# A change to a kernel

A Trainium2 kernel in Tile. Each change is traced through the code before it is run; then its result is given, and at the end why.

## The inputs

From the reference program:

~~~python
D_MODEL = 1024
BATCH = 1
SEQ = 2048
DEPTH = 1
N_MIXERS = 2
N_MEM = 256
MEM_HEADS = 4
MEM_HD = 64
SB_HEADS = 12
SB_HD = 64
SB_BLOCK = 128
HG_HEADS = 6
HG_DK = 128
HG_DV = 128
HG_CHUNK = 64
D_FF = 4 * D_MODEL
D_MIX = SB_HEADS * SB_HD + MEM_HEADS * MEM_HD
SB_PROJ = 3 * SB_HEADS * SB_HD + MEM_HEADS * MEM_HD
HG_PROJ = 2 * HG_HEADS * HG_DK + 2 * HG_HEADS * HG_DV + MEM_HEADS * MEM_HD
N_LAYERS_A = (DEPTH + N_MIXERS - 1) // N_MIXERS
N_LAYERS_B = (DEPTH + N_MIXERS - 2) // N_MIXERS
DN_ALPHA = (2 * DEPTH) ** 0.25
DN_BETA = (8 * DEPTH) ** -0.25
LN_EPS = 1e-5
RMS_EPS = 1e-6
kernel_name = "hybrid_stickbreak_hgrn2_memxattn_deepnorm"
_drawn_inputs = setup_inputs
def setup_inputs(seed: int = 0) -> dict:
    key = jax.random.key(seed)
    ks = jax.random.split(key, 16)
    d_hg = HG_HEADS * HG_DK
    nrm = jax.random.normal
    return {
        "x": nrm(ks[0], (BATCH, SEQ, D_MODEL), jnp.float32),
        "mem": nrm(ks[1], (BATCH, N_MEM, D_MODEL), jnp.float32),
        "w_in_sb": nrm(ks[2], (N_LAYERS_A, D_MODEL, SB_PROJ), jnp.float32) * D_MODEL ** -0.5,
        "w_in_hg": nrm(ks[3], (N_LAYERS_B, D_MODEL, HG_PROJ), jnp.float32) * D_MODEL ** -0.5,
        "w_mem_kv": nrm(ks[4], (DEPTH, D_MODEL, 2 * MEM_HEADS * MEM_HD), jnp.float32) * D_MODEL ** -0.5,
        "lower_bounds": 1.0 + 0.1 * nrm(ks[5], (DEPTH, d_hg), jnp.float32),
        "hg_norm_g": 1.0 + 0.05 * nrm(ks[6], (N_LAYERS_B, HG_HEADS * HG_DV), jnp.float32),
        "w_out": nrm(ks[7], (DEPTH, D_MIX, D_MODEL), jnp.float32) * (D_MIX ** -0.5 * DN_BETA),
        "ln_mix_g": 1.0 + 0.05 * nrm(ks[8], (DEPTH, D_MODEL), jnp.float32),
        "ln_mix_b": 0.02 * nrm(ks[9], (DEPTH, D_MODEL), jnp.float32),
        "w_up": nrm(ks[10], (DEPTH, D_MODEL, D_FF), jnp.float32) * D_MODEL ** -0.5,
        "w_down": nrm(ks[11], (DEPTH, D_FF, D_MODEL), jnp.float32) * (D_FF ** -0.5 * DN_BETA),
        "ln_ffn_g": 1.0 + 0.05 * nrm(ks[12], (DEPTH, D_MODEL), jnp.float32),
        "ln_ffn_b": 0.02 * nrm(ks[13], (DEPTH, D_MODEL), jnp.float32),
    }
def setup_inputs(seed=0):
    import zlib
    import numpy as np
    out = dict(_drawn_inputs(seed))
    spreads = {}
    factors = {'ln_mix_b': 2.728, 'ln_ffn_b': 2.755}
    for name, (base, spread) in spreads.items():
        noise = np.random.default_rng([zlib.crc32(name.encode()), seed]).standard_normal(out[name].shape)
        drawn = base * np.exp(spread * noise) if base else spread * noise
        out[name] = __import__('jax').numpy.asarray(drawn.astype(out[name].dtype))
    for name, factor in factors.items():
        out[name] = (out[name] * factor).astype(out[name].dtype)
    return out
~~~

## The kernel

This version passes the check below.

~~~python
import math
from contextlib import ExitStack, nullcontext
import concourse.bass as bass
import concourse.tile as tile
from concourse import mybir
from concourse.masks import make_identity
from concourse._compat import with_exitstack
F32 = mybir.dt.float32
F16 = mybir.dt.float16
BF16 = mybir.dt.bfloat16
AF = mybir.ActivationFunctionType
ALU = mybir.AluOpType
AX = mybir.AxisListType
P = 128
C = 512
HD = 64
ALPHA = 2.0 ** 0.25
EPS = 1e-5
SX = 2.0 ** 5
SW = 2.0 ** 11
SP = 2.0 ** 14
SH = 2.0 ** 2
SD = 2.0 ** 12
ISQ = 1.0 / SW
SCORE = HD ** -0.5 / (SX * SX)
ISSUE = mybir.DependencyInfo(mybir.DependencyClass.NoSync, mybir.DependencyReason.DATA)
MASKED = -(2.0 ** 66)
@with_exitstack
def trunk_layer(ctx: ExitStack, tc: tile.TileContext, x, mem, w_in, w_kv, w_out,
                g1, b1, w_up, w_down, g2, b2, out):
    nc = tc.nc
    V, A, G, T = nc.vector, nc.scalar, nc.gpsimd, nc.tensor
    S, D = x.shape
    KT = D // P
    NM = mem.shape[0]
    NMB = NM // P
    MF = w_kv.shape[1] // 2
    SBW = (w_in.shape[1] - MF) // 3
    NP = SBW // P
    MP = MF // P
    NKO = w_out.shape[0] // P
    FF = w_up.shape[1]
    NF = FF // P
    NT = S // P
    NC = S // C
    TB = C // P
    NH = D // C
    HB = KT // 2
    sb = ctx.enter_context(tc.tile_pool(name="sb", bufs=1))
    banks = ExitStack()
    pools = {}
    def open_banks(**bufs):
        banks.close()
        pools["ps"] = banks.enter_context(tc.tile_pool(name="ps", bufs=1, space=bass.MemoryType.PSUM))
        pools["bufs"] = bufs
    ctx.callback(banks.close)
    open_banks(z=4, pt=1, av=1, pj=2)
    dr = ctx.enter_context(tc.tile_pool(name="dr", bufs=1, space=bass.MemoryType.DRAM))
    DMA_DIAG = (2, 3)
    BUFS = dict(X=16, g=15, st=3, ws=5, et=7, p2=6, tt=2, pw=4)
    def sbt(tag, shape, dt, name):
        return sb.tile(shape, dt, tag=tag, name=name, bufs=BUFS[tag])
    def pst(tag, name):
        return pools["ps"].tile([P, C], F32, tag=tag, name=name, bufs=pools["bufs"][tag])
    free_banks = [("pj",)]
    bank_i = [0]
    def pst_any(name):
        bank_i[0] += 1
        return pst(free_banks[0][bank_i[0] % len(free_banks[0])], name)
    idf = sb.tile([P, P], F32, name="idf")
    make_identity(nc, idf)
    idb = sb.tile([P, P], BF16, name="idb")
    make_identity(nc, idb)
    mask = sb.tile([P, P], BF16, name="mask")
    G.memset(mask, MASKED)
    G.affine_select(out=mask, in_=mask, pattern=[[1, P]], compare_op=ALU.is_ge, fill=0.0,
                    base=0, channel_multiplier=-1)
    zero = sb.tile([P, 1], F32, name="zero")
    V.memset(zero, 0.0)
    hot = [0]
    clock = [None]
    due = {}
    def later(n, fn):
        if clock[0] is None:
            fn()
        else:
            due.setdefault(clock[0] + n, []).append(fn)
    def run(work):
        for _ in work:
            pass
    def split_w(w, src, scale, on_pool):
        if on_pool:
            V.tensor_scalar(src, src, scale, None, ALU.mult)
            V.tensor_copy(w[:, 0, :], src)
            G.tensor_tensor(w[:, 1, :], src, w[:, 0, :], ALU.subtract)
        else:
            A.activation(w[:, 0, :], src, AF.Copy, scale=scale)
            V.scalar_tensor_tensor(w[:, 1, :], src, scale, w[:, 0, :], ALU.mult, ALU.subtract)
        return w
    def early():
        return tc.high_priority() if hot[0] else nullcontext()
    W = {}
    def load_w(key, src, shape, n, tag="ws"):
        s = sbt("st", shape, F32, f"s{key}")
        w = sbt(tag, [P, 2, D], F16, f"w{key}")
        W[key] = w
        with early():
            nc.sync.dma_start(s, src)
        flat = s if len(shape) == 2 else s.rearrange("p k f -> p (k f)")
        def high():
            with early():
                A.activation(w[:, 0, :], flat, AF.Copy, scale=SW)
                later(1, low)
        def low():
            with early():
                V.scalar_tensor_tensor(w[:, 1, :], flat, SW, w[:, 0, :], ALU.mult, ALU.subtract)
        later(n, high)
    def load_cols(w, c0, key, n=3):
        load_w(key, w[:, c0:c0 + P].rearrange("(k p) f -> p k f", p=P), [P, KT, P], n)
    def cols(key):
        return W[key].rearrange("p j (k f) -> p j k f", f=P)
    def split_ps(hi, lo, src, scale):
        with early():
            A.activation(hi, src, AF.Copy, scale=scale)
            V.scalar_tensor_tensor(lo, src, scale, hi, ALU.mult, ALU.subtract)
    xT = {}
    def make_xT(store, src_tiles, c, nm):
        for h in range(2):
            for j in range(2):
                t = sbt("X", [P, HB, C], F16, f"{nm}{j}{c}_{h}")
                for k in range(HB):
                    store[c, j, h * HB + k] = t[:, k, :]
            for k in range(h * HB, (h + 1) * HB):
                pt = pst(("pt", "z")[k % 2], f"xt{c}_{k}")
                for i in range(TB):
                    T.transpose(pt[:, i * P:(i + 1) * P], src_tiles[i][:, k * P:(k + 1) * P], idf)
                split_ps(store[c, 0, k], store[c, 1, k], pt, SX)
    def xs(store, c, j, k, sl=slice(0, C)):
        return store[c, j, k][:, sl]
    PASSES = ((0, 0), (0, 1), (1, 0))
    mT = []
    kvm = []
    def mem_load():
        kvm.append(sbt("g", [P, 2, 2 * MP * NM], F16, "kvm"))
        memt = []
        for m in range(NMB):
            t = sbt("st", [P, D], F32, f"mem{m}")
            nc.sync.dma_start(t, mem[m * P:(m + 1) * P, :])
            memt.append(t)
        mT.extend(sbt("ws", [P, KT, NM], F16, f"mT{j}") for j in range(2))
        for k2 in range(KT // 2):
            pt = pst(("pt", "z")[k2 % 2], f"mt{k2}")
            for kk in range(2):
                for m in range(NMB):
                    T.transpose(pt[:, kk * NM + m * P:kk * NM + (m + 1) * P],
                                memt[m][:, (2 * k2 + kk) * P:(2 * k2 + kk + 1) * P], idf)
            ptv = pt.rearrange("p (k m) -> p k m", m=NM)
            split_ps(mT[0][:, 2 * k2:2 * k2 + 2, :], mT[1][:, 2 * k2:2 * k2 + 2, :], ptv, SX)
    def km():
        return kvm[0][:, 0].rearrange("p (h j m) -> p h j m", j=2, m=NM)
    def vm():
        return kvm[0][:, 1].rearrange("p (m h j f) -> p m h j f", m=NMB, h=MP, j=2)
    def mem_keys(hp, wt):
        wt = cols(wt)
        pp = pst_any(f"kmp{hp}")
        n = 0
        for k in range(KT):
            for a, b in PASSES:
                T.matmul(pp[:, :NM], lhsT=wt[:, a, k, :], rhs=mT[b][:, k, :], start=n == 0, stop=n == 3 * KT - 1)
                n += 1
        split_ps(km()[:, hp, 0, :], km()[:, hp, 1, :], pp[:, :NM], ISQ)
    def mem_values(hp, wt):
        wt = cols(wt)
        pp = pst_any(f"vmp{hp}")
        for m in range(NMB):
            n = 0
            for k in range(KT):
                for a, b in PASSES:
                    T.matmul(pp[:, m * P:(m + 1) * P], lhsT=mT[b][:, k, m * P:(m + 1) * P], rhs=wt[:, a, k, :],
                             start=n == 0, stop=n == 3 * KT - 1)
                    n += 1
        ppv = pp[:, :NM].rearrange("p (m f) -> p m f", m=NMB)
        split_ps(vm()[:, :, hp, 0, :], vm()[:, :, hp, 1, :], ppv, ISQ)
    kv_work = [(mem_keys, hp, hp * P, f"wkm{hp}") for hp in range(MP)]
    kv_work += [(mem_values, hp, MF + hp * P, f"wvm{hp}") for hp in range(MP)]
    def load_x(c):
        xtile = []
        for i in range(c * TB, (c + 1) * TB):
            t = sbt("g", [P, D], F32, f"x{i}")
            nc.sync.dma_start(t, x[i * P:(i + 1) * P, :])
            xtile.append(t)
        make_xT(xT, xtile, c, "xT")
    def proj_cols(key, c, pp):
        wt = cols(key)
        n = 0
        for a, b in PASSES:
            for k in range(KT):
                T.matmul(pp, lhsT=wt[:, a, k, :], rhs=xs(xT, c, b, k), start=n == 0, stop=n == 3 * KT - 1)
                n += 1
                yield C
    def evict(hi, lo, pp):
        def high():
            A.activation(hi, pp, AF.Copy, scale=ISQ)
            later(1, lambda: V.scalar_tensor_tensor(lo, pp, ISQ, hi, ALU.mult, ALU.subtract))
        later(1, high)
    def q_chunk(key, c, name):
        pp = pst_any("p" + name)
        if c % 2 == 0:
            two = sbt("g", [P, 2, 2, C], F16, name)
            for d in range(2):
                qq[f"{key}_{c + d}"] = two[:, d]
        q = qq[name]
        yield from proj_cols(key, c, pp)
        evict(q[:, 0, :], q[:, 1, :], pp)
    def score_pair(banks, q, i, keys, stop=True):
        for n, (a, b) in enumerate(PASSES):
            for h in range(2):
                rows = slice(h * HD, (h + 1) * HD)
                T.matmul(banks[h], lhsT=q[rows, a, i * P:(i + 1) * P], rhs=keys(b)[rows], start=n == 0,
                         stop=stop and n == 2)
    kept_mix = {}
    mix = [dr.tile([TB, P, NKO, 2, P], F16, name=f"mix{c}") for c in range(NC)]
    def store_mix(av, c, ko, name, end=None):
        last = c == NC - 1 and end is not None and ko >= NP - 2
        t = sbt("tt" if last else "p2", [P, TB, 2, P], F16, name)
        if last:
            kept_mix[ko] = t
        avv = av.rearrange("p (t n) -> p t n", n=P)
        def store():
            nc.sync.dma_start(mix[c][:, :, ko, :, :].rearrange("t p j n -> p t j n"), t)
        if end is None:
            split_ps(t[:, :, 0, :], t[:, :, 1, :], avv, 1.0 / SP)
            store()
            return
        o = sbt("et", [P, TB, P], F32, "o" + name)
        V.scalar_tensor_tensor(o, avv, 1.0 / SP, end[:, :, None].broadcast_to([P, TB, P]), ALU.mult, ALU.add)
        def high():
            A.activation(t[:, :, 0, :], o, AF.Copy)
            (V if ko in kept_mix else G).tensor_tensor(t[:, :, 1, :], o, t[:, :, 0, :], ALU.subtract)
            if ko not in kept_mix:
                later(1, store)
        later(1, high)
    def turn(dst, w, name):
        n = w.shape[1] // P
        src = w.rearrange("p (n s) -> p n s", s=P)
        t = sbt("p2", [P, 2 * TB, P], F16, name)
        hi, lo = t[:, 0:2 * n:2, :], t[:, 1:2 * n:2, :]
        A.activation(hi, src, AF.Copy)
        G.tensor_tensor(lo, src, hi, ALU.subtract)
        nc.sync.dma_start(dst[:, :2 * n, :], t[:, :2 * n, :].rearrange("p n s -> p (n s)"), transpose=True)
    def turn_short(dsts, ws, name):
        n = ws[0].shape[1] // P
        pt = pst("pt", "p" + name)
        for h in range(2):
            for i in range(n):
                T.transpose(pt[:, (h * n + i) * P:(h * n + i + 1) * P], ws[h][:, i * P:(i + 1) * P], idf)
        def split():
            for h in range(2):
                ptv = pt[:, h * n * P:(h + 1) * n * P].rearrange("p (n s) -> p n s", s=P)
                split_ps(dsts[h][:, 0:2 * n:2, :], dsts[h][:, 1:2 * n:2, :], ptv, 1.0)
        later(1, split)
    def av_step(av, vv, pT, i0, first, last):
        for n, (a, b) in enumerate(PASSES):
            for h in range(2):
                T.matmul(av[h * HD:(h + 1) * HD, i0 * P:].rearrange("p (t n) -> p t n", n=P), lhsT=vv(h, a),
                         rhs=pT(h, b)[:, i0:, :], start=first and n == 0, stop=last and n == 2)
    def mem_attend():
        for hp in range(MP):
            load_cols(w_in, 3 * SBW + hp * P, f"qm{hp}")
            for c in range(NC):
                run(q_chunk(f"qm{hp}", c, f"qm{hp}_{c}"))
                q = qq[f"qm{hp}_{c}"]
                pT = sbt("pw", [P, TB, 2 * TB, P], F16, f"pm{hp}_{c}")
                zs = [pst("z", f"zm{hp}_{c}_{n}") for n in range(4)]
                for i in range(TB):
                    score_pair([zs[i // 2 * 2 + h][:, i % 2 * NM:(i % 2 + 1) * NM] for h in range(2)], q, i,
                               lambda j: km()[:, hp, j, :])
                for n in range(4):
                    i0, h = n // 2 * 2, n % 2
                    zv = zs[n].rearrange("p (h m) -> p h m", h=2)
                    mx = sb.tile([P, 2], F32, name="mx", bufs=4)
                    V.tensor_reduce(mx, zv, axis=AX.X, op=ALU.max)
                    nmx = sb.tile([P, 2], F32, name="nmx", bufs=4)
                    V.tensor_scalar(nmx, mx, -SCORE, None, ALU.mult)
                    e = sbt("et", [P, C], F32, f"em{hp}_{c}_{n}")
                    sm = sb.tile([P, 2], F32, name="sm", bufs=4)
                    for i in range(2):
                        A.activation(e[:, i * NM:(i + 1) * NM], zv[:, i, :], AF.Exp, bias=nmx[:, i:i + 1],
                                     scale=SCORE, accum_out=sm[:, i:i + 1])
                    rs = sb.tile([P, 2], F32, name="rs", bufs=4)
                    V.reciprocal(rs, sm)
                    V.tensor_scalar(rs, rs, SP, None, ALU.mult)
                    t = sbt("p2", [P, 2, 2 * NMB, P], F16, f"w{hp}_{c}_{n}")
                    for i in range(2):
                        ei = e[:, i * NM:(i + 1) * NM].rearrange("p (n s) -> p n s", s=P)
                        hi, lo = (t[:, i, j::2, :] for j in range(2))
                        A.activation(hi, ei, AF.Identity, scale=rs[:, i:i + 1])
                        V.scalar_tensor_tensor(lo, ei, rs[:, i:i + 1], hi, ALU.mult, ALU.subtract)
                    for i in range(2):
                        nc.sync.dma_start(pT[:, i0 + i, 2 * NMB * h:2 * NMB * (h + 1), :],
                                          t[:, i].rearrange("p n s -> p (n s)"), transpose=True)
                av = pst("av", f"avm{hp}_{c}")
                for m in range(NMB):
                    av_step(av, lambda h, j: vm()[:, m, hp, j, h * HD:(h + 1) * HD],
                            lambda h, j: pT[:, :, 2 * (h * NMB + m) + j, :], 0, m == 0, m == NMB - 1)
                store_mix(av, c, NP + hp, f"mm{hp}_{c}")
                yield
    kk, qq, vv, vend = {}, {}, {}, {}
    def proj_v(p, c):
        if c == 0:
            vend[p] = sb.tile([P, NC * TB], F32, name="vend", bufs=3)
        if c % 2 == 0:
            vv[p, c // 2] = sbt("g", [P, 2, 2, TB, P], F16, f"v{p}_{c}")
        ends, to = vend[p], vv[p, c // 2][:, c % 2]
        pp = pst_any(f"vp{p}_{c}")
        yield from proj_cols(f"v{p}", c, pp)
        d = sbt("et", [P, C], F32, f"vd{p}_{c}")
        df = sbt("et", [P, C], F32, f"ve{p}_{c}")
        def copy():
            A.activation(d, pp, AF.Copy, scale=ISQ)
            A.activation(ends[:, c * TB:(c + 1) * TB], d[:, P - 1::P], AF.Copy)
            if c:
                A.activation(df[:, 0:1], d[:, 0:1], AF.Identity, bias=ends[:, c * TB - 1:c * TB], scale=-1.0)
            else:
                A.activation(df[:, 0:1], d[:, 0:1], AF.Copy, scale=-1.0)
            later(1, diff)
        def diff():
            V.tensor_tensor(df[:, 1:], d[:, :C - 1], d[:, 1:], ALU.subtract)
            later(1, split)
        def split():
            t = sbt("tt", [P, 2, C], F16, f"vt{p}_{c}")
            A.activation(t[:, 0, :], df, AF.Copy)
            G.tensor_tensor(t[:, 1, :], df, t[:, 0, :], ALU.subtract)
            later(1, lambda: nc.sync.dma_start(to.rearrange("p j t n -> p (j t) n"),
                                               t.rearrange("p j c -> p (j c)"), transpose=True))
        later(1, copy)
    def proj_k(p, c):
        if c == 0:
            kk[p] = [sbt("g", [P, S], F16, f"k{p}_{j}") for j in range(2)]
        pp = pst_any(f"kp{p}_{c}")
        yield from proj_cols(f"k{p}", c, pp)
        hi, lo = (kk[p][j][:, c * C:(c + 1) * C] for j in range(2))
        evict(hi, lo, pp)
    def proj_q(p, c):
        yield from q_chunk(f"q{p}", c, f"q{p}_{c}")
    class Score:
        def __init__(self, p, c, pc, h, i):
            self.p, self.c, self.pc, self.h, self.i = p, c, pc, h, i
            self.diag = pc == c
            self.W = (i + 1) * P if self.diag else C
            self.name = f"{p}_{c}_{pc}_{i}_{h}"
    def score(pair):
        t = pair[0]
        for u in pair:
            u.z = pst("z", "z" + u.name)
        score_pair([u.z[:, :t.W] for u in pair], qq[f"q{t.p}_{t.c}"], t.i,
                   lambda j: kk[t.p][j][:, t.pc * C:t.pc * C + t.W], not t.diag)
        if t.diag:
            for u in pair:
                T.matmul(u.z[:, t.W - P:t.W], lhsT=idb, rhs=mask, start=False, stop=True)
    def stay(pair):
        for t in pair:
            A.activation(t.z[:, :t.W], t.z[:, :t.W], AF.Sigmoid, scale=-SCORE)
    carries = {}
    def scan(pair):
        for t in pair:
            t.e = sbt("et", [P, C], F32, "e" + t.name)
            init = SP if t.diag else carries[t.p, t.c, t.pc + 1][:, t.i, t.h:t.h + 1]
            V.tensor_tensor_scan(t.e[:, t.W - 1::-1], t.z[:, t.W - 1::-1], zero[:, 0:1].broadcast_to([P, t.W]), init,
                                 ALU.mult, ALU.add)
    weights = {}
    def spread(pair):
        t = pair[0]
        key = t.p, t.c, t.pc
        if t.i == 0:
            carries[key] = sb.tile([P, TB, 2], F32, name="carry", bufs=3)
            for h in range(2):
                weights[key, h] = sbt("pw", [P, TB, 2 * TB, P], F16, f"w{t.p}_{t.c}_{t.pc}_{h}")
        if t.diag and t.i not in DMA_DIAG:
            turn_short([weights[key, h][:, t.i] for h in range(2)], [u.e[:, :t.W] for u in pair], "t" + t.name)
        for u in pair:
            if not t.diag or t.i in DMA_DIAG:
                turn(weights[key, u.h][:, t.i], u.e[:, :t.W], "t" + u.name)
            if t.pc > 0:
                A.activation(carries[key][:, t.i, u.h:u.h + 1], u.e[:, 0:1], AF.Copy)
    sums = {}
    def gather(p, c, pc, sblk):
        if pc == c and sblk == 0:
            sums[p, c] = pst("av", f"av{p}_{c}")
        vt = vv[p, pc // 2]
        av_step(sums[p, c], lambda h, j: vt[:, pc % 2, j, sblk, h * HD:(h + 1) * HD],
                lambda h, j: weights[(p, c, pc), h][:, :, 2 * sblk + j, :],
                sblk if pc == c else 0, pc == c and sblk == 0, pc == 0 and sblk == TB - 1)
        if pc == 0 and sblk == TB - 1:
            later(1, lambda: store_mix(sums[p, c], c, p, f"m{p}_{c}", vend[p][:, c * TB:(c + 1) * TB]))
    SHARE = (0.62, 0.89, 0.78, 0.96), 1.0
    OWN = (3100, 4300, 2200, 2500), 1800
    VALUES = 4200, 6500
    BEHIND = 4
    def attention(segments, tail):
        first = nc.cur_bb.bb.instructions[-1] if nc.cur_bb.bb.instructions else None
        steps, starts = [], {}
        for blocks, done, units in segments:
            mine = [[Score(p, c, pc, h, i) for h in range(2)] for p, c in blocks for pc in range(c, -1, -1)
                    for i in range(TB)]
            starts[len(steps)] = units, len(mine), done
            steps += mine
        N = len(steps)
        share = [SHARE[0][t.i] if t.diag else SHARE[1] for t, _ in steps]
        own = [OWN[0][t.i] if t.diag else OWN[1] for t, _ in steps]
        for n, (t, _) in enumerate(steps):
            if t.i == TB - 1 and n + 1 + BEHIND < N:
                own[n + 1 + BEHIND] += VALUES[0] if t.diag else VALUES[1]
        def deal(begin, count, total):
            mine = range(begin, begin + count)
            low, high = 0, 10 * (total + sum(own))
            for _ in range(60):
                rate = (low + high) / 2
                parts = [max(0, rate * share[n] - own[n]) for n in mine]
                low, high = (rate, high) if sum(parts) < total else (low, rate)
            return [sum(parts[:k + 1]) for k in range(count)]
        work, spent, total = None, 0, 0
        for n in range(-1, N + BEHIND + 3):
            clock[0] = n
            if n in starts:
                if work is not None:
                    run(work)
                units, count, done = starts[n]
                begin, spent, total = n, 0, sum(k for k, _ in units)
                plan = deal(n, count, total / done)
                work = (cost for _, u in units for cost in u())
            for fn in due.pop(n, []):
                fn()
            if n + 1 < N:
                score(steps[n + 1])
                stay(steps[n + 1])
            if 0 <= n < N:
                scan(steps[n])
            if 0 <= n - 1 < N:
                spread(steps[n - 1])
                t = steps[n - 1][0]
                if t.i == TB - 1:
                    for sblk in range(TB):
                        later(BEHIND, lambda t=t, sblk=sblk: gather(t.p, t.c, t.pc, sblk))
            if work is not None:
                while spent < min(total, plan[min(n - begin, len(plan) - 1)]):
                    cost = next(work, None)
                    if cost is None:
                        spent = total
                        break
                    spent += cost
                if n >= N:
                    run(work)
            if n == N:
                tail()
        n += 1
        while due:
            clock[0] = n
            for fn in due.pop(n, []):
                fn()
            n += 1
        clock[0] = None
        ins = nc.cur_bb.bb.instructions
        last = {}
        on = first is None
        for i in ins:
            if on and i.engine in ENGINES:
                if i.engine in last:
                    tc.add_manual_dep(i, last[i.engine].name, ISSUE, reason="in order")
                last[i.engine] = i
            on = on or i is first
    gb = {}
    def load_gb(g, b, tiles):
        for nm, t, k in (("g", g, 0), ("b", b, 1)):
            for n in range(NH):
                gb[nm, n] = tiles[n][k]
                nc.sync.dma_start(gb[nm, n], t[n * C:(n + 1) * C].rearrange("(o d) -> o d", o=1).broadcast_to([P, C]))
    def ln_stats(mv, r, name):
        st = sb.tile([P, NH, 6], F32, name="lnst", bufs=3)
        for n in range(NH):
            V.bn_stats(st[:, n, :], r[:, n * C:(n + 1) * C])
        V.bn_aggr(mv, st)
    def ln_rstd(mv, n, eps):
        ve = sb.tile([P, TB], F32, name="lnve", bufs=4)[:, :n]
        V.tensor_scalar(ve, mv[:, :, 1], eps, None, ALU.add)
        sd = sb.tile([P, TB], F32, name="lnsd", bufs=4)[:, :n]
        A.activation(sd, ve, AF.Sqrt)
        rs = sb.tile([P, TB], F32, name="lnrs", bufs=4)[:, :n]
        V.reciprocal(rs, sd)
        t = sb.tile([P, TB], F32, name="lnt", bufs=4)[:, :n]
        V.tensor_tensor(t, rs, rs, ALU.mult)
        V.tensor_tensor(t, t, ve, ALU.mult)
        V.tensor_scalar(t, t, -0.5, 1.5, ALU.mult, ALU.add)
        V.tensor_tensor(rs, rs, t, ALU.mult)
        return rs
    def ln_apply(r, mean, rstd, late, then=None):
        nb = sb.tile([P, 1], F32, name="lnnb", bufs=4)
        V.tensor_scalar(nb, mean, rstd, -1.0, ALU.mult, ALU.mult)
        def scale():
            A.activation(r, r, AF.Identity, bias=nb, scale=rstd)
            later(1, gains)
        def gains():
            for n in range(NH):
                sl = r[:, n * C:(n + 1) * C]
                G.tensor_tensor(sl, sl, gb["g", n], ALU.mult)
            later(1, shifts)
        def shifts():
            for n in range(NH):
                sl = r[:, n * C:(n + 1) * C]
                (G if late > n else V).tensor_tensor(sl, sl, gb["b", n], ALU.add)
            if then is not None:
                then()
        later(1, scale)
    acc = {}
    x1 = dr.tile([NT, P, D], F32, name="x1")
    mixed = {}
    moments = {}
    def out_proj_load(tb, tag="st"):
        c, i = divmod(tb, TB)
        mt = sbt(tag, [P, NKO, 2, P], F16, f"mx{tb}")
        if c == NC - 1:
            nc.sync.dma_start(mt[:, :NP - 2], mix[c][i][:, :NP - 2])
            nc.sync.dma_start(mt[:, NP:], mix[c][i][:, NP:])
        else:
            nc.sync.dma_start(mt, mix[c][i])
        mixed[tb] = mt
        acc[tb] = sbt("X" if tb < NT // 2 else "g", [P, D], F32, f"acc{tb}")
        nc.sync.dma_start(acc[tb], x[tb * P:(tb + 1) * P, :])
    def out_proj(tb, n):
        c, i = divmod(tb, TB)
        mt, a = mixed[tb], acc[tb]
        pp = pst_any(f"op{tb}_{n}")
        m = 0
        if c < NC - 1:
            order = [(k, ab) for ab in PASSES for k in range(NKO)]
        else:
            order = [(k, ab) for ks in ((*range(NP, NKO), *range(NP - 1)), (NP - 1,)) for ab in PASSES for k in ks]
        for k, (ka, kb) in order:
            lhs = kept_mix[k][:, i, ka, :] if c == NC - 1 and NP - 2 <= k < NP else mt[:, k, ka, :]
            T.matmul(pp, lhsT=lhs, rhs=W[f"o{k}"][:, kb, n * C:(n + 1) * C], start=m == 0, stop=m == 3 * NKO - 1)
            m += 1
            yield C
        def add():
            sl = a[:, n * C:(n + 1) * C]
            with early():
                V.scalar_tensor_tensor(sl, sl, ALPHA * SX * SW, pp, ALU.mult, ALU.add)
            if n == NH - 1:
                later(1, stats)
        def stats():
            if i == 0:
                moments[c] = sb.tile([P, TB, 2], F32, name="mv", bufs=2)
            ln_stats(moments[c][:, i, :], a, f"s{tb}")
            if i == TB - 1:
                later(1, norm)
        def norm():
            rs = ln_rstd(moments[c], TB, EPS * (SX * SW) ** 2)
            for j in range(TB):
                later(1 + j, lambda j=j: apply(j, rs))
        def apply(j, rs):
            t = c * TB + j
            keep_rows = (lambda: nc.sync.dma_start(x1[t], acc[t])) if t >= NT // 2 else None
            ln_apply(acc[t], moments[c][:, j, 0:1], rs[:, j:j + 1], 0, keep_rows)
        later(1, add)
    GROUP = 2
    LEAD = 0.1
    SINGLE = 2
    NFP = FF // (2 * P)
    A11, A12, A22, S1, S2, S3, S4 = range(7)
    B11, B21, B22, T1, T2, T3, T4 = range(7)
    A21, B12 = S1, T1
    def split_sb(hi, lo, src, scale):
        with early():
            A.activation(hi, src, AF.Copy, scale=scale)
            V.scalar_tensor_tensor(lo, src, scale, hi, ALU.mult, ALU.subtract)
    def left_operands(half, rows, bank, tiles):
        c0, c1 = 2 * half, 2 * half + 1
        turn = [0]
        for n, s in enumerate((A11, S2, S1, A12, S3, A22, S4)):
            nm = f"op{half}_{s}"
            if n % 2:
                tiles[s] = sbt("pw", [P, TB, 2 * HB, P], F16, nm)
            else:
                tiles[s] = [sbt("g", [P, TB, HB, P], F16, f"{nm}_{j}") for j in range(2)]
        def put(s, i, src):
            if isinstance(tiles[s], list):
                turn[0] += 1
                pt = pst(bank[turn[0] % len(bank)], f"ot{half}_{s}_{i}")
                for k in range(HB):
                    T.transpose(pt[:, k * P:(k + 1) * P], src[:, k * P:(k + 1) * P], idf)
                split_ps(tiles[s][0][:, i], tiles[s][1][:, i], pt.rearrange("p (k n) -> p k n", n=P), SX)
                return
            t = sbt("p2", [P, 2, C], F16, f"ot{half}_{s}_{i}")
            split_sb(t[:, 0], t[:, 1], src, SX)
            with early():
                nc.sync.dma_start(tiles[s][:, i], t.rearrange("p j c -> p (j c)"), transpose=True)
        for i in range(TB):
            a0, a1 = rows(c0, i), rows(c1, i)
            tmp = [sbt(tag, [P, C], F32, f"os{half}_{i}_{n}") for n, tag in enumerate(("et",) * 4)]
            put(A11, i, a0[:, :C])
            with early():
                V.tensor_tensor(tmp[0], a1[:, :C], a1[:, C:], ALU.add)
                V.tensor_tensor(tmp[1], tmp[0], a0[:, :C], ALU.subtract)
            put(S2, i, tmp[1])
            put(S1, i, tmp[0])
            put(A12, i, a0[:, C:])
            with early():
                G.tensor_tensor(tmp[2], a0[:, :C], a1[:, :C], ALU.subtract)
            put(S3, i, tmp[2])
            put(A22, i, a1[:, C:])
            with early():
                G.tensor_tensor(tmp[3], a0[:, C:], tmp[1], ALU.subtract)
            put(S4, i, tmp[3])
            yield
    def operand(tiles, s, j, k):
        return tiles[s][j][:, :, k, :] if isinstance(tiles[s], list) else tiles[s][:, :, j * HB + k, :]
    kept = {}
    def keep(key, t, shape):
        kept[key] = dr.tile(shape, F16, name="kept" + "_".join(map(str, key)))
        nc.sync.dma_start(kept[key], t)
    def right_sums(b11, b12, b21, b22, view, name):
        def diff(x, y, n):
            t = view(sbt("p2", [P, C], F32, f"t{n}_{name}"))
            G.tensor_tensor(t, x, y, ALU.subtract)
            return t
        t1 = diff(b12, b11, 1)
        t2 = diff(b22, t1, 2)
        t3 = diff(b22, b12, 3)
        t4 = diff(b21, t2, 4)
        return t1, t2, t3, t4
    def up_right(fp, nm):
        raw = []
        for i in range(2):
            t = sbt("st", [P, HB, 2 * P], F32, f"wu{nm}_{i}")
            nc.sync.dma_start(t, w_up[i * HB * P:(i + 1) * HB * P, fp * 2 * P:(fp + 1) * 2 * P]
                              .rearrange("(k p) f -> p k f", p=P))
            raw.append(t)
        b11, b12 = raw[0][:, :, :P], raw[0][:, :, P:]
        b21, b22 = raw[1][:, :, :P], raw[1][:, :, P:]
        t1, t2, t3, t4 = right_sums(b11, b12, b21, b22, lambda t: t.rearrange("p (k f) -> p k f", f=P), nm)
        def right(key, *srcs):
            n = len(srcs)
            t = sbt("ws" if n == 2 else "p2", [P, n, 2, HB, P], F16, f"rt{nm}")
            for i, s in enumerate(srcs):
                split_sb(t[:, i, 0], t[:, i, 1], s, SW)
            keep(("up", fp, key), t, [P, n, 2, HB, P])
            return [t[:, i] for i in range(n)]
        r11, rt2 = right(0, b11, t2)
        rt1, r21 = right(1, t1, b21)
        rt3, rt4 = right(2, t3, t4)
        r22, = right(3, b22)
        return r11, rt2, rt1, r21, rt3, rt4, r22
    def up(half, fp, ops, hl, wr, g, plain):
        nm = f"{half}_{fp}"
        if half:
            def right(i, n):
                t = sbt("ws" if n == 2 else "p2", [P, n, 2, HB, P], F16, f"rt{nm}")
                nc.sync.dma_start(t, kept["up", fp, i])
                return [t[:, i] for i in range(n)]
            r11, rt2 = right(0, 2)
            rt1, r21 = right(1, 2)
            rt3, rt4 = right(2, 2)
            r22, = right(3, 1)
        else:
            r11, rt2, rt1, r21, rt3, rt4, r22 = up_right(fp, nm)
        def prod(bank, s, r, start):
            bv = bank.rearrange("p (t n) -> p t n", n=P)
            n = 0
            for a, b in PASSES:
                for k in range(HB):
                    T.matmul(bv, lhsT=r[:, a, k, :], rhs=operand(ops, s, b, k), start=start and n == 0,
                             stop=n == 3 * HB - 1, skip_group_check=not start)
                    n += 1
        def activate(t, s, src=None):
            A.activation(t, t if src is None else src, AF.Relu, scale=math.sqrt(SH) / (SX * SW))
            if s is not None:
                A.activation(hl[s][:, g, 0, :], t, AF.Square)
            A.activation(t, t, AF.Square)
            if s is not None:
                V.tensor_tensor(hl[s][:, g, 1, :], t, hl[s][:, g, 0, :], ALU.subtract)
        def put(s, t):
            split_sb(hl[s][:, g, 0, :], hl[s][:, g, 1, :], t, 1.0)
        def sums(h11, h12, h21, h22):
            s1 = sbt("et", [P, C], F32, f"s1_{nm}")
            V.tensor_tensor(s1, h21, h22, ALU.add)
            put(S1, s1)
            s2 = sbt("et", [P, C], F32, f"s2_{nm}")
            V.tensor_tensor(s2, s1, h11, ALU.subtract)
            put(S2, s2)
            V.tensor_tensor(h21, h11, h21, ALU.subtract)
            put(S3, h21)
            V.tensor_tensor(h12, h12, s2, ALU.subtract)
            put(S4, h12)
        ba = pst("bk", f"upa{nm}")
        bb = pst("bk", f"upb{nm}")
        bc = pst("bk", f"upc{nm}")
        prod(ba, A11, r11, True)
        u1 = sbt("et", [P, C], F32, f"u1_{nm}")
        A.activation(u1, ba, AF.Copy)
        prod(bb, S2, rt2, True)
        u2 = sbt("et", [P, C], F32, f"u2_{nm}")
        V.tensor_tensor(u2, bb, u1, ALU.add)
        prod(bc, S1, rt1, True)
        u3 = sbt("et", [P, C], F32, f"u3_{nm}")
        V.tensor_tensor(u3, bc, u1, ALU.add)
        prod(ba, A12, r21, False)
        h11 = sbt("et", [P, C], F32, f"r_{nm}")
        activate(h11, A11, ba)
        prod(bb, S3, rt3, False)
        V.tensor_tensor(u3, bb, u3, ALU.add)
        prod(bc, S4, r22, False)
        V.tensor_tensor(u2, bc, u2, ALU.add)
        prod(bb, A22, rt4, False)
        V.tensor_tensor(u1, bb, u1, ALU.add)
        activate(u3, A22)
        activate(u1, A21 if plain else None)
        activate(u2, A12)
        if not plain:
            sums(h11, u2, u1, u3)
        if half:
            return
        rows = []
        for f in range(2 * fp, 2 * fp + 2):
            t = sbt("st", [P, D], F32, f"wd{nm}_{f}")
            nc.sync.dma_start(t, w_down[f * P:(f + 1) * P, :])
            rows.append(t)
        b11, b12, b21, b22 = (r[:, n * C:(n + 1) * C] for r in rows for n in range(2))
        ts = (b12,) if plain else right_sums(b11, b12, b21, b22, lambda t: t, "d" + nm)
        for s, t in zip((B11, B21, B22, T1, T2, T3, T4), (b11, b21, b22) + ts):
            split_sb(wr[s][:, g, 0, :], wr[s][:, g, 1, :], t, SD)
            keep(("down", fp, s), wr[s][:, g], [P, 2, C])
    def down(half, n, hl, wr, first, plain):
        c0, c1 = 2 * half, 2 * half + 1
        done = []
        def prod(i, bank, s, r, start):
            m = 0
            for g in range(n):
                for a, b in PASSES:
                    mm = T.matmul(bank, lhsT=hl[s][:, g, a, i * P:(i + 1) * P], rhs=wr[r][:, g, b, :],
                                  start=start and m == 0, stop=m == 3 * n - 1, skip_group_check=not start)
                    if plain and start and m == 0 and len(done) > 3:
                        tc.add_manual_dep(mm.ins, done[-4].ins.name, ISSUE, reason="bank by bank")
                    m += 1
            done.append(mm)
        def add(i, c, h, t, u):
            sl = acc[c * TB + i][:, h * C:(h + 1) * C]
            if first:
                V.scalar_tensor_tensor(sl, sl, ALPHA * SH * SD, t, ALU.mult, ALU.add)
            else:
                V.tensor_tensor(sl, sl, t, ALU.add)
            if u is not None:
                G.tensor_tensor(sl, sl, u, ALU.add)
        if plain:
            for i in range(TB):
                for c, ak in ((c0, (A11, A12)), (c1, (A21, A22))):
                    for h, bk in enumerate(((B11, B21), (B12, B22))):
                        bank = pst("bk", f"dn{half}_{i}_{c}_{h}")
                        prod(i, bank, ak[0], bk[0], True)
                        prod(i, bank, ak[1], bk[1], False)
                        add(i, c, h, bank, None)
                    yield
            return
        for i0 in range(0, TB, 2):
            two = (i0, i0 + 1)
            ba, bb, bc, u1, u2, u3 = {}, {}, {}, {}, {}, {}
            for i in two:
                ba[i] = pst("bk", f"dna{half}_{i}")
                prod(i, ba[i], A11, B11, True)
                u1[i] = sbt("tt", [P, C], F32, f"v1_{half}_{i}")
                A.activation(u1[i], ba[i], AF.Copy)
            for i in two:
                prod(i, ba[i], A12, B21, False)
                add(i, c0, 0, ba[i], None)
            for i in two:
                bb[i] = pst("bk", f"dnb{half}_{i}")
                prod(i, bb[i], S2, T2, True)
                u2[i] = sbt("et", [P, C], F32, f"v2_{half}_{i}")
                V.tensor_tensor(u2[i], bb[i], u1[i], ALU.add)
            for i in two:
                bc[i] = pst("bk", f"dnc{half}_{i}")
                prod(i, bc[i], S1, T1, True)
                add(i, c1, 1, bc[i], None)
            for i in two:
                prod(i, bb[i], S3, T3, False)
                u3[i] = sbt("et", [P, C], F32, f"v3_{half}_{i}")
                V.tensor_tensor(u3[i], bb[i], u1[i], ALU.add)
                sl = acc[c1 * TB + i][:, C:]
                G.tensor_tensor(sl, sl, u3[i], ALU.add)
            for i in two:
                prod(i, bc[i], S4, B22, False)
                add(i, c0, 1, bc[i], u2[i])
            for i in two:
                prod(i, bb[i], A22, T4, False)
                add(i, c1, 0, bb[i], u1[i])
            yield
            yield
    def finish(tbs):
        n = len(tbs)
        mv = sb.tile([P, 2, 2], F32, name="mv2", bufs=3)[:, :n]
        for j, tb in enumerate(tbs):
            ln_stats(mv[:, j, :], acc[tb], f"f{tb}")
        rs = ln_rstd(mv, n, EPS * (SH * SD) ** 2)
        for j, tb in enumerate(tbs):
            a = acc[tb]
            if tb < NT // 2 or tb % TB < TB - 1:
                ln_apply(a, mv[:, j, 0:1], rs[:, j:j + 1], 2 if tb < NT // 2 else 1)
                nc.sync.dma_start(out[tb * P:(tb + 1) * P, :], a)
                continue
            for h in range(NH):
                sl = a[:, h * C:(h + 1) * C]
                V.scalar_tensor_tensor(sl, sl, mv[:, j, 0:1], gb["g", h], ALU.subtract, ALU.mult)
                V.scalar_tensor_tensor(sl, sl, rs[:, j:j + 1], gb["b", h], ALU.mult, ALU.add)
                nc.sync.dma_start(out[tb * P:(tb + 1) * P, h * C:(h + 1) * C], sl)
    def fill(units, n):
        while n > 0 and units:
            try:
                next(units[0])
                n -= 1
            except StopIteration:
                units.pop(0)
    UNIT = 3 * KT * C
    ENGINES = {e.engine for e in (V, A, G, T, nc.sync)}
    def unit(fn, *args):
        return UNIT, lambda: fn(*args)
    def once(fn, *args):
        def go():
            fn(*args)
            return iter(())
        return 0, go
    def qkv_load(p, what):
        return once(load_cols, w_in, {"q": 0, "k": SBW, "v": 2 * SBW}[what] + p * P, f"{what}{p}")
    def out_load(k):
        return once(load_w, f"o{k}", w_out[k * P:(k + 1) * P, :], [P, D], 3, "X")
    def out_units(tbs):
        units = []
        for tb in tbs:
            units += [once(out_proj_load, tb), unit(out_proj, tb - 1, 0), unit(out_proj, tb - 1, 1)]
        return units
    mem_load()
    for c in range(NC):
        if c < len(kv_work):
            fn, hp, c0, nm = kv_work[c]
            load_cols(w_kv, c0, nm)
            fn(hp, nm)
        load_x(c)
    for k, what in enumerate("vkq"):
        load_cols(w_in, (2 * SBW, SBW, 0)[k], f"{what}0")
    members = mem_attend()
    free_banks[0] = ("pj", "pj", "pt")
    for c in range(NC):
        for _ in range(2):
            next(members, None)
        for fn in (proj_v, proj_k, proj_q):
            run(fn(0, c))
    free_banks[0] = ("pj",)
    for what in "vkq":
        load_cols(w_in, {"q": 0, "k": SBW, "v": 2 * SBW}[what] + P, f"{what}1")
    segments = []
    for p in range(NP - 2):
        if p < NP - 3:
            units = [unit(proj_v, p + 1, c) for c in range(NC)]
            units += [unit(fn, p + 1, c) for c in range(NC) for fn in (proj_k, proj_q)]
            if p < NP - 4:
                loads = [qkv_load(p + 2, w) for w in "vkq"]
            else:
                loads = [qkv_load(p + 2, "v"), qkv_load(p + 3, "v")]
        else:
            units = [unit(proj_v, q, c) for q in (p + 1, p + 2) for c in range(NC)]
            units += [unit(fn, q, 0) for q in (p + 1, p + 2) for fn in (proj_k, proj_q)]
            loads = []
            units[4:4] = [qkv_load(p + 1, "k"), qkv_load(p + 1, "q")]
            units[8:8] = [qkv_load(p + 2, "k"), qkv_load(p + 2, "q")]
        for k, load in enumerate(loads):
            units.insert(len(units) - len(loads) + k, load)
        segments.append(([(p, c) for c in range(NC)], 0.95, units))
    a, b = NP - 2, NP - 1
    def kq(p, c):
        return [unit(fn, p, c) for fn in (proj_k, proj_q)]
    def gamma():
        gbt = [sbt("ws", [P, D], F32, f"gb1_{n}") for n in range(NH)]
        load_gb(g1, b1, [(t[:, :C], t[:, C:]) for t in gbt])
    outs = {c: [[once(out_proj_load, tb), unit(out_proj, tb, 0), unit(out_proj, tb, 1)]
                for tb in range(c * TB, (c + 1) * TB)] for c in range(NC - 1)}
    flat = []
    for c in range(NC - 1):
        for load, u0, u1 in outs[c]:
            flat.append([load, u0, u1])
    seq = []
    for j, (load, u0, u1) in enumerate(flat):
        ahead = [flat[j + 1][0]] if j + 1 < len(flat) else []
        seq += ahead + [u0, u1]
    def take(n):
        got, out = 0, []
        while seq and (got < n or seq[0][0] == 0):
            got += seq[0][0] > 0
            out.append(seq.pop(0))
        return out
    def among(units, k):
        return [u for j, unit in enumerate(units) for u in (unit, out_load(k + j))]
    segments.append(([(a, 0)], 0.7, among(kq(a, 1), 0)))
    segments.append(([(b, 0)], 0.7, among(kq(b, 1), 2)))
    segments.append(([(a, 1)], 0.8, among(kq(a, 2), 4)))
    segments.append(([(b, 1)], 0.8, [flat[0][0]] + among(kq(b, 2), 6)))
    segments.append(([(a, 2)], 0.8, kq(a, 3) + take(4)))
    segments.append(([(b, 2)], 0.8, kq(b, 3) + [once(gamma)] + take(4)))
    segments.append(([(a, 3)], 1.0, take(8)))
    final = take(8)
    final[-1:-1] = [once(out_proj_load, (NC - 1) * TB + i, "ws" if i < TB - 1 else "st") for i in range(TB)]
    segments.append(([(b, 3)], 0.9, final))
    lastly = [out_proj((NC - 1) * TB + i, n) for i in range(TB) for n in range(NH)]
    def tail():
        free_banks[0] = ("z",)
        for work in lastly[:4]:
            for _ in range(3 * (NKO - 1)):
                next(work)
    attention(segments, tail)
    ops = {}
    hot[0] = 1
    fill([left_operands(0, lambda c, i: acc[c * TB + i], ("pt", "pj", "pj"), ops)], 99)
    hot[0] = 0
    for work in lastly:
        run(work)
    open_banks(bk=8)
    gbs = sbt("pw", [P, 4, C], F32, "gb2")
    def x1_rows(c, i):
        t = sbt("st", [P, D], F32, f"xr{c}_{i}")
        nc.sync.dma_start(t, x1[c * TB + i])
        return t
    for half in range(NC // 2):
        if half == 0:
            load_gb(g2, b2, [(gbs[:, 0], gbs[:, 1]), (gbs[:, 2], gbs[:, 3])])
        for f0 in range(0, NFP, GROUP):
            fps = range(f0, min(f0 + GROUP, NFP))
            hl = [sbt("X", [P, GROUP, 2, C], F16, f"hl{half}_{f0}_{s}") for s in range(7)]
            wr = [sbt("g", [P, GROUP, 2, C], F16, f"wr{half}_{f0}_{s}") for s in range(7)]
            last = fps[-1] == NFP - 1
            if half:
                for s in (B11, B21, B22, T1) if last else range(7):
                    for g, fp in enumerate(fps):
                        nc.sync.dma_start(wr[s][:, g], kept["down", fp, s])
            for g, fp in enumerate(fps):
                up(half, fp, ops, hl, wr, g, last)
                if half > 0 and fp == 0:
                    for tb in range(2 * half * TB, 2 * (half + 1) * TB):
                        if tb % 2 == 0:
                            finish([tb - 2 * TB, tb - 2 * TB + 1])
                        acc[tb] = sbt("X", [P, D], F32, f"acc{tb}")
                        nc.sync.dma_start(acc[tb], x1[tb])
            work = down(half, len(fps), hl, wr, f0 == 0, last)
            behind = None
            if last and half + 1 < NC // 2:
                ops = {}
                behind = left_operands(half + 1, x1_rows, ("bk",), ops)
            for n, _ in enumerate(work):
                i = n // 2
                if behind:
                    if n % 2:
                        next(behind)
                elif last:
                    with tc.high_priority():
                        if i >= SINGLE:
                            finish([(2 * half + n % 2) * TB + i])
                        elif n % 2:
                            finish([(2 * half + 1) * TB + i, 2 * half * TB + i])
            if behind:
                fill([behind], 99)
_INS = ['x', 'mem', 'w_in_sb', 'w_mem_kv', 'w_out', 'ln_mix_g', 'ln_mix_b', 'w_up', 'w_down', 'ln_ffn_g', 'ln_ffn_b']
_OUTS = [((1, 2048, 1024), 'float32')]
def kernel(**inputs):
    import numpy as _np
    import concourse.bacc as _bacc
    import concourse.tile as _tile
    from concourse import mybir as _mybir
    from concourse.bass_utils import run_bass_kernel_spmd as _run
    nc = _bacc.Bacc("TRN2", target_bir_lowering=False, num_devices=1, dynamic_dma_scratch_size=1024)
    arrays, args = {}, []
    for name in _INS:
        a = _np.ascontiguousarray(inputs[name])
        arrays[f"in_{name}_dram"] = a
        args.append(nc.dram_tensor(f"in_{name}_dram", a.shape, _mybir.dt.from_np(a.dtype), kind="ExternalInput").ap())
    for i, (shape, dtype) in enumerate(_OUTS):
        dt = _mybir.dt.from_np(_np.dtype(dtype))
        args.append(nc.dram_tensor(f"out_{i}_dram", shape, dt, kind="ExternalOutput").ap())
    with _tile.TileContext(nc, schedule_with_timeline_sim=True) as tc:
        trunk_layer(tc, *[a[0] for a in args])
    r = _run(nc, [arrays], core_ids=[0])
    got = tuple(r.results[0][f"out_{i}_dram"] for i in range(len(_OUTS)))
    return got[0]
~~~

## The check

Each version is built for the chip and then run in the instruction-level simulator with its race detector on. The run must end, and the outputs must be finite and agree with the reference within bounds. A version can fail by a data race, a semaphore race, a deadlock, NaN or inf, wrong values, a read of memory that it has not written, or a refusal by the build. The simulator fills memory that was never written with NaN and refuses most reads of bytes that still belong to an earlier tile. Tile gives a tile its slot at its first write; tiles of one tag take their slots in the order in which the code first writes them, while other ready work may be reordered; a deadlock over slots is found when the kernel is built.

## Change 1, to the kernel above

~~~diff
--- before.py
+++ after.py
@@ -115,7 +115,7 @@
             with early():
                 V.scalar_tensor_tensor(w[:, 1, :], flat, SW, w[:, 0, :], ALU.mult, ALU.subtract)
         later(n, high)
-    def load_cols(w, c0, key, n=3):
+    def load_cols(w, c0, key, n=6):
         load_w(key, w[:, c0:c0 + P].rearrange("(k p) f -> p k f", p=P), [P, KT, P], n)
     def cols(key):
         return W[key].rearrange("p j (k f) -> p j k f", f=P)
@@ -452,7 +452,9 @@
                 if n >= N:
                     run(work)
             if n == N:
-                tail()
+                tail(0)
+            if n == N + BEHIND:
+                tail(1)
         n += 1
         while due:
             clock[0] = n
@@ -829,7 +831,7 @@
     def qkv_load(p, what):
         return once(load_cols, w_in, {"q": 0, "k": SBW, "v": 2 * SBW}[what] + p * P, f"{what}{p}")
     def out_load(k):
-        return once(load_w, f"o{k}", w_out[k * P:(k + 1) * P, :], [P, D], 3, "X")
+        return once(load_w, f"o{k}", w_out[k * P:(k + 1) * P, :], [P, D], 6, "X")
     def out_units(tbs):
         units = []
         for tb in tbs:
@@ -907,9 +909,9 @@
     final[-1:-1] = [once(out_proj_load, (NC - 1) * TB + i, "ws" if i < TB - 1 else "st") for i in range(TB)]
     segments.append(([(b, 3)], 0.9, final))
     lastly = [out_proj((NC - 1) * TB + i, n) for i in range(TB) for n in range(NH)]
-    def tail():
+    def tail(k):
         free_banks[0] = ("z",)
-        for work in lastly[:4]:
+        for work in lastly[2 * k:2 * k + 2]:
             for _ in range(3 * (NKO - 1)):
                 next(work)
     attention(segments, tail)
~~~

### Trace

1. Hunks in order.
 - `load_cols` default `n=3` becomes 6. It moves when `high`/`low` are emitted, touching tag `ws` (5 slots) and staging tag `st` (3 slots).
 - In `attention`, `tail()` becomes `tail(0)` at n == N and `tail(1)` at n == N+4.
 - `out_load` changes 3 to 6: the W tiles o0..o7 in tag `X`, and `st`.
 - `tail(k)` advances `lastly[2k:2k+2]`, so two `z` banks per call.

2. Mechanism. `later(n, high)` puts the first write of `w` at clock+6, and `high` puts `low` at +1 more. `W[key] = w` is set at once, so a consumer emitted earlier finds the tile without any write. Before `attention`, `clock[0]` is None and everything runs directly, so only loads inside segments matter.

3. Constants: NP=6, NKO=8, NC=4, UNIT=3*8*512=12288. Segments 0..3 have 40 steps each, then (4,0) is 160-163, (5,0) 164-167, (4,1) 168-175, (5,1) 176-183, (4,2) 184-195.

4. Is v4 ready? Segment 2 has units u0..u9, v4, u10, v5, u11. `deal` spreads 155217 and gives rate about 7665. The cumulative plan is 120027 at relative step 32 and 125892 at 33, so 122880 is passed at 33. `high` comes at 39 and `low` at 40. The next segment starts at 40, where plan[0] is 0. v4 is ready.

5. Segment 3: k4/q4 load after 4 units and k5/q5 after 6. The plan reaches 49152 at relative step 15 and 73728 at 21. k4's `low` is at 22, and its projection starts after 8 units (98304), later still. At 21, q5 is a fourth `st` tile, with k4, q4 and k5 held. Its DMA must wait for k4's `low`, which is emitted at the start of 22 and whose `high` was emitted at the start of 21. Nothing on ScalarE or VectorE in that gap needs a sync DMA queued after q5's, so no cycle shows.

6. The o-loads, by `among`: k unit, load, q unit, load. Does the second load run in its own segment? `total` is 24576, and the loop condition `spent < min(total, ...)` is false once the q unit's last yield is counted. The generator is not resumed past that yield until `run(work)` at the next segment start, with the clock already at the new n.
 - o0: 162; o1: 164; o2: 166; o3: 168.
 - At 168, o3's DMA waits for o0's `low`, emitted at 169, another short wait without a cycle.
 - o4: 172, o5: 176.

7. Segment (5,1): total/done is 30720 and rate about 8014. The cumulative plan is 2832, 6883, 12076, 12076, 18290, 24504 for 177..182. The k unit ends at 12288, so o6 loads at 181, with `high` at 187 and `low` at 188. The q unit reaches 24576 at 182, and the generator stops there. Therefore o7 loads at 184, under `run(work)`. Its `high` is due at 190 and its `low` at 191.

8. When is W["o7"] first read? Segment (4,2) holds k, q, then `out_proj_load(1)`, out_proj(0,0), out_proj(0,1), and so on: six units, 73728/0.8=92160. Own costs include 4200 at 184, 6500 at 188 and 4200 at 192. The sum 11.25r-41400=92160 gives r about 11872.
 Parts from 184: 60, 6266, 7060, 8897, 3572, 10072. Cumulative: 60, 6326, 13386, 22283, 25855, 35927.

9. The q unit ends at 24576, so out_proj(0,0) begins at 188 with three matmuls. At 189 the plan allows 35927. The eighth matmul, `rhs=W[f"o{k}"][:, kb, n * C:(n + 1) * C]` with k=7, kb=0, ends at 28672 and is emitted at 189. `high` for o7 is in `due[190]`. The second pass, kb=1, is also emitted at 189 for most k, including k=7 at the sixteenth matmul (32768).
 So the read is emitted one step before the tile's first write. The margin is about 7000 cost units, far beyond rounding. With the old delay, `high` fell at 187 and `low` at 188, ahead of this read.

10. Can ordering rescue it? Dependencies follow emission, and the per-engine `in order` edges keep that sequence. The read precedes the write, so nothing makes PE wait for o7. The tile's slot is given only at its first write, so the operand is unwritten or another tile's bytes.

11. The tail hunk: `range(-1, N + BEHIND + 3)` includes N+4, so both calls occur. Each work advances 21 matmuls, which stop before k=NP-1. Four `z` banks serve four outputs. No fault found there.

12. Weighing: the `st` waits resolve, the tail split holds, and the o7 read before its write is certain from the plan. Forecast: a read of memory never written, met at the first out_proj; NaN downstream or a build stop on the unplaced tile are the lesser alternatives.

Verdict before the run: it reads memory that it has not written, or goes out of bounds (chance of passing: 4 in 100).

### Result

The version read memory that it had not written, or went out of bounds.

~~~text
RuntimeError: Attempt to read data for sbuf tensor wo7_9683 (id: 1248) accessed memory that's potentially conflicting with
  - xT12_1_413 (line 62, id: 44)
~~~

## Trying a fix

Steps 9 and 10 found this: `wo7_9683` (id 1248) is tile `o7`, read before its first write, on bytes of X tile `xT12_1_413` (id 44, line 62). The load must start sooner; putting each load before its unit in `among` keeps the delay of 6.

~~~diff
--- before.py
+++ after.py
@@ -898,5 +898,5 @@
         return out
     def among(units, k):
-        return [u for j, unit in enumerate(units) for u in (unit, out_load(k + j))]
+        return [u for j, unit in enumerate(units) for u in (out_load(k + j), unit)]
     segments.append(([(a, 0)], 0.7, among(kq(a, 1), 0)))
     segments.append(([(b, 0)], 0.7, among(kq(b, 1), 2)))
~~~

The `o7` load moves from 184 to 181, where the k unit ends, so `high` is at 187 and `low` at 188, before the read at 189. Loads fall near 160, 162, 164, 166, 169, 172, 177 and 181. With three `st` slots, `o3` still waits one step for `o0`, and `mx0` shares from 177. `o7` is the ninth X claim, after chunk 2's last use. A pass is likely; the split tail remains unproven. Chance of passing: 86 in 100.

The patched version passed the check.

The run confirms that the earlier load cures the fault with all of change 1 kept; the patched version was not run on a chip. The patch writes no wait itself; with o7's writes now emitted before the reads, Tile makes the reads wait for them. What it gives up is room: `o0` to `o7` take their `st` and `X` slots sooner. "The load must start sooner" is too strong: a delay of 4 in `out_load` would put o7's writes at 188 and 189, ahead of their reads. No run tested the split tail alone.

## Why change 1 failed

The rule is one of emission order: a write emitted after the read cannot be its source, and `W[key] = w` hands out the tile before any write. What protected these lines was the old delay of 3, short enough for a load that ran only at the next segment's start.

A chip would be harmed too (not run): the Trainium skill's architecture page says engines synchronize only through semaphores, and no wait for a later write can precede this read. The matmul would multiply by stale values.

The trace in hindsight. The forecast was right, by the true cause. Steps 6 to 9 decided it, and recounting the plans gives the same steps.

Step 9: "is also emitted at 189 for most k" understates. Spending reaches 26112 at 188 and 36352 at 189, so 23 matmuls are out and the second pass is emitted at 189 for all eight k.

The doubts in steps 5 and 11, the fourth `st` tile behind the longer `load_cols` delay and the split tail, are settled for the check: the patched version keeps both. Step 6's wait of o3 on o0 remains there too, with o3 loaded at 166 and o0's `low` at 167, and it did not deadlock. Step 10 left open "unwritten or another tile's bytes"; the message points to another tile's.

To carry over. When a change moves a load call, the deferred writes of its tile or a reader, compute the step at which each affected load runs, and compare the step of each write with that of the first read of what it writes. A load placed after a segment's last unit needs most care, since here it runs only at the next segment's start.
